# A change to a kernel

A Trainium2 kernel in raw Bass. Each change is traced through the code before it is run; then its result is given, and at the end why.

## The inputs

From the reference program:

~~~python
D_MODEL = 1024
BATCH = 1
SEQ = 256
DEPTH = 1
HEAD_DIM = 64
N_NSA_HEADS = 8
N_NSA_KV = 2
NSA_REP = N_NSA_HEADS // N_NSA_KV
N_FOX_HEADS = 4
N_SB_HEADS = 4
D_NSA = N_NSA_HEADS * HEAD_DIM
D_FOX = N_FOX_HEADS * HEAD_DIM
D_SB = N_SB_HEADS * HEAD_DIM
D_MIX = D_NSA + D_FOX + D_SB
N_NSA_BRANCH = 3
CMP_LEN = 32
CMP_STRIDE = 16
CMP_HIDDEN = 128
SEL_LEN = 64
SEL_TOPK = 16
WINDOW = 512
Q_BLOCK = 128
N_EXPERTS = 32
TOP_K = 4
D_EXPERT = D_MODEL
SWIGLU_LIMIT = 7.0
SWIGLU_ALPHA = 1.702
MOE_BLOCK = 256
DEEPNORM_ALPHA = (2 * DEPTH) ** 0.25
DEEPNORM_BETA = (8 * DEPTH) ** -0.25
LN_EPS = 1e-5
RMS_EPS = 1e-6
NEG_INF = -1e30
FORGET_BIAS_INIT = 3.0
COL_NSA_Q = D_NSA
COL_NSA_KV = N_NSA_BRANCH * 2 * N_NSA_KV * HEAD_DIM
COL_NSA_GATE = N_NSA_BRANCH * N_NSA_HEADS
COL_FOX_QKV = 3 * D_FOX
COL_FOX_F = N_FOX_HEADS
COL_SB_QKV = 3 * D_SB
OFF_NSA_KV = COL_NSA_Q
OFF_NSA_GATE = OFF_NSA_KV + COL_NSA_KV
OFF_FOX_QKV = OFF_NSA_GATE + COL_NSA_GATE
F32 = jnp.float32
~~~

The reference program's inputs, by name, type and shape:

~~~text
x: float32 [1, 256, 1024]
w_in: float32 [1, 1024, 2844]
b_in: float32 [1, 2844]
cmp_pos_k: float32 [1, 32, 64]
cmp_pos_v: float32 [1, 32, 64]
cmp_w1_k: float32 [1, 2048, 128]
cmp_w2_k: float32 [1, 128, 64]
cmp_w1_v: float32 [1, 2048, 128]
cmp_w2_v: float32 [1, 128, 64]
g_out: float32 [1, 1024]
w_out: float32 [1, 1024, 1024]
ln1_g: float32 [1, 1024]
ln1_b: float32 [1, 1024]
router_w: float32 [1, 1024, 32]
router_b: float32 [1, 32]
w_gate_up: float32 [1, 32, 1024, 2048]
b_gate_up: float32 [1, 32, 2048]
w_down: float32 [1, 32, 1024, 1024]
b_down: float32 [1, 32, 1024]
ln2_g: float32 [1, 1024]
ln2_b: float32 [1, 1024]
~~~

## The kernel

This version passes the check below. Parts that the changes do not touch are left out, as marked.

~~~python
from contextlib import ExitStack
import concourse.bass as bass
from concourse import mybir
ALU = mybir.AluOpType
ACT = mybir.ActivationFunctionType
AX = mybir.AxisListType
F32 = mybir.dt.float32
BF16 = mybir.dt.bfloat16
U32 = mybir.dt.uint32
I32 = mybir.dt.int32
P = 128
TOKENS = 256
TB = TOKENS // P
D = 1024
KT = D // P
DH = 64
CMP_LEN, CMP_STRIDE, CMP_BLOCKS = 32, 16, 16
N_EXPERTS = 32
TOP_K = 4
PAIRS = N_EXPERTS // 2
IN_ORDER = 3
SLOTS = 64
XSLOTS = 32
MAX_EXTRA = (TOKENS - SLOTS) // XSLOTS
EXPERTS_PADDED = N_EXPERTS + 2
GU_CHUNKS = 4
DN_CHUNKS = 4
assert KT == 2 * GU_CHUNKS == 2 * DN_CHUNKS
ALPHA = 2.0 ** 0.25
SCALE = DH ** -0.5
LN_EPS, RMS_EPS = 1e-5, 1e-6
LIMIT, SWIGLU_ALPHA = 7.0, 1.702
MASKED = -1e30
NOT_ROUTED = -4096.0
N_ROWS, G_OUT_COL = 57, 49
GELU_C = 0.7978845608028654
C_Q, C_KC, C_VC, C_KS, C_VS, C_KW, C_VW, C_GATE = 0, 512, 640, 768, 896, 1024, 1152, 1280
C_FQ, C_FK, C_FV, C_FF, C_BQ, C_BK, C_BV, D_IN = 1304, 1560, 1816, 2072, 2076, 2332, 2588, 2844
V_SEL, V_WIN, V_GATE, V_FOX, V_F, V_SB, V_COLS = 0, 128, 256, 280, 536, 540, 796
W_IN_GROUPS = [(C_KC, C_KS), (C_KS, C_FQ), (0, C_KC), (C_FQ, C_FV), (C_FV, C_BQ), (C_BQ, C_BV), (C_BV, D_IN)]
def slope(head):
    return 2.0 ** (-8.0 * (head + 1) / 8)
def hybrid_layer(nc, x, w_in, b_in, pos_k, pos_v, w1_k, w2_k, w1_v, w2_v, g_out, w_out, ln1_g, ln1_b,
                 router_w, router_b, w_gu, b_gu, w_dn, b_dn, ln2_g, ln2_b, out):
    with ExitStack() as ctx:
        def sb(name, cols, dt=F32):
            return ctx.enter_context(nc.sbuf_tensor(name, [P, cols], dt))
        def sem(name):
            return ctx.enter_context(nc.semaphore(name))
        GU = KT * 2 * D
        WB = sb("WB", 2 * GU + KT * D)
# ... lines 52 to 63 left out
        def w_cols(grp, k, c, n):
            a = W_IN_GROUPS[grp][0]
            return w_in_g[grp][:, k, c - a:c - a + n]
        wo_sb = dn_slot
        def carver(region):
            at = [0]
            def take(cols, **shape):
                a = region[:, at[0]:at[0] + cols]
                at[0] += cols
                if shape:
                    names = " ".join(shape)
                    a = a.rearrange(f"p ({names}) -> p {names}", **shape)
                return a
            return take
        X = sb("X", TB * D)
# ... lines 79 to 100 left out
        ysb = take(1024, n=2, d=512)
# ... lines 102 to 105 left out
        CTx = take(TB * P, b=TB, t=P)
# ... lines 107 to 109 left out
        CT = take(TB * P, b=TB, t=P)
# ... lines 111 to 119 left out
        K = sb("K", 1202)
        take = carver(K[:, :])
        ident = take(P)
# ... lines 123 to 126 left out
        lg = take(TB * N_EXPERTS, b=TB, e=N_EXPERTS)
# ... lines 128 to 140 left out
        before = take(2 * P)
# ... lines 142 to 146 left out
        QUARTER = GU // GU_CHUNKS
# ... lines 148 to 160 left out
        V = take(TB * V_COLS, b=TB, c=V_COLS)
# ... lines 162 to 165 left out
        L = [take(768) for _ in range(3)]
        PT = [take(768) for _ in range(2)]
# ... lines 168 to 173 left out
        VCZ = take(512, h=8, d=DH)
# ... lines 175 to 206 left out
        lt = take(TB * 4, b=TB, h=4)
        ncq = take(TB * 4, b=TB, h=4)
        cmx = take(16)
        csm = take(16)
        ones1 = take(1)
        PB = [ctx.enter_context(nc.psum_tensor(f"PB{i}", [P, 512], F32)) for i in range(8)]
        names = """x_in smalls rows_ld rows_ps bv_ld w1ld wo_ld ln_ld ln2_ld bdn_ld bgu_ld cst zer xt_ps xt_sb proj
        ev_dve ev_act kvp_ok g_in g_exp hid hid_dve hid_act hidt hidt_sb kcv kcv_sb csc cexp_in cexp pc pct
        pct_sb logf lf_act clq clq_sb fb_ps fb_ok tables masks sc ttr exp scaled pts pta ptb pv oscaled
        ssq_acc zs zcp sps zmk spm incl arg aexp ssqm rms_in rms_p op ymix lnstat lnp x1ok x1t x1tsb lgt
        route ract rsum cntp routed xin ysb_ok ysb_dv clip cur cse xclip xcur wt_ps xa ohs oht ga
        xg_ok guc g_ok sig act at actT dn_used ct ct_sb comb xoh xga xxg xct xctd xgu gu xguc xdnc xgok xsig
        xact xat xactT xyd fout outd v_self a_self p_self lgp lgc foldok nx_ok wts_ok ctxz ysbz ctz xgs xgt""".split()
        s = {n: sem("s_" + n) for n in names}
        s_win = [sem(f"s_win{i}") for i in range(len(W_IN_GROUPS))]
        s_gul = [[sem(f"s_gul{e}{c}") for c in range(GU_CHUNKS)] for e in range(2)]
        s_dnl = [[sem(f"s_dnl{e}{c}") for c in range(DN_CHUNKS)] for e in range(2)]
        block = ctx.enter_context(nc.Block())
        feat = [("kc", C_KC, 0), ("vc", C_VC, 0), ("ks", C_KS, 1), ("kw", C_KW, 1),
                ("q0", 0, 2), ("q1", 1, 2), ("q2", 2, 2), ("q3", 3, 2),
                ("fq0", C_FQ, 3), ("fq1", C_FQ + P, 3), ("fk0", C_FK, 3), ("fk1", C_FK + P, 3),
                ("bq0", C_BQ, 5), ("bq1", C_BQ + P, 5), ("bk0", C_BK, 5), ("bk1", C_BK + P, 5)]
        toks = {"vs": (C_VS, 128, V_SEL, 1), "vw": (C_VW, 152, V_WIN, 1), "vf": (C_FV, 260, V_FOX, 4),
                "vb": (C_BV, 256, V_SB, 6)}
        early = ["kc", "vc", "ks", "kw", "vw.0", "vw.1", "q0", "q1", "q2", "q3", "vs.0", "vs.1"]
        late = ["fq0", "fq1", "fk0", "fk1", "vf.0", "vf.1", "bq0", "bq1", "bk0", "bk1", "vb.0", "vb.1"]
        outputs = early + late
        NL = len(outputs) - 2
# ... lines 235 to 248 left out
        NU = len(units)
        NSA = 8
# ... lines 251 to 257 left out
        def need(eng, what):
            n, v = ready[what]
            eng.wait_ge(s[n], v)
        def chain(eng, name):
            n = [0]
            def link(ins):
                n[0] += 1
                ins.then_inc(s[name], 1)
                eng.wait_ge(s[name], n[0])
            return link
        @block.sync
        def _(sp_):
# ... lines 270 to 293 left out
            def load_gu(i, par, c):
                kk = KT // GU_CHUNKS
                src = gu_v[2 * i + par] if isinstance(i, int) else gu_v[bass.ds(2 * i + par, 1)].rearrange("e p h m n -> (e p) h m n")
                sp.dma_start(gu_slot[par][:, kk * c:kk * c + kk, :], src[:, c // 2, 2 * (c % 2):2 * (c % 2) + 2, :]).then_inc(s_gul[par][c], 16)
            def load_dn(i, par, c):
                kk = KT // DN_CHUNKS
                src = dn_v[2 * i + par] if isinstance(i, int) else dn_v[bass.ds(2 * i + par, 1)].rearrange("e p h m n -> (e p) h m n")
                sp.dma_start(dn_slot[:, kk * c:kk * c + kk, :], src[:, c // 2, 2 * (c % 2):2 * (c % 2) + 2, :]).then_inc(s_dnl[par][c], 16)
            def count_extra_blocks(e):
                n = sp.value_load(nx[0:1, e:e + 1] if isinstance(e, int) else nx[0:1, bass.ds(e, 1)], min_val=0, max_val=MAX_EXTRA)
                sp.reg_add(xcount, xcount, n)
            def use_by_extra_blocks(c):
                return sp.snap(sp.snap(xcount, min_val=0, max_val=96) * 4 + (c + 1), min_val=1, max_val=4 * 97)
# ... lines 307 to 335 left out
            for c in range(DN_CHUNKS):
                load_dn(0, 0, c)
            sp.wait_ge(s["nx_ok"], 1)
            def next_gu(i, par):
                for c in range(GU_CHUNKS):
                    xc = use_by_extra_blocks(c)
                    sp.wait_ge(s["guc"], i * (2 * GU_CHUNKS) + (par * GU_CHUNKS + c + 1))
                    sp.wait_ge(s["xguc"], xc)
                    load_gu(i + 1, par, c)
            def next_dn(i, par):
                for c in range(DN_CHUNKS):
                    xc = use_by_extra_blocks(c)
                    sp.wait_ge(s["dn_used"], i * (2 * DN_CHUNKS) + (par * DN_CHUNKS + c + 1))
                    sp.wait_ge(s["xdnc"], xc)
                    load_dn(i + par, 1 - par, c)
# ... lines 351 to 366 left out
            for b in range(TB):
                for h in range(2):
                    sp.wait_ge(s["fout"], 2 * b + h + 1)
                    sp.dma_start(out[0, P * b:P * b + P, 512 * h:512 * h + 512], yf[:, b, 512 * h:512 * h + 512])\
                      .then_inc(s["outd"], 16)
            sp.wait_ge(s["outd"], 16 * 2 * TB)
        @block.gpsimd
        def _(pool):
# ... lines 375 to 384 left out
            pool.iota(dist[:, 0:P], [[1, P]], base=0, channel_multiplier=-1,
                      allow_small_or_imprecise_dtypes=True).then_inc(s["tables"], 1)
            pool.iota(dist[:, P:384], [[1, 256]], base=-P, channel_multiplier=-1,
                      allow_small_or_imprecise_dtypes=True).then_inc(s["tables"], 1)
            for t in (bqz, kv2[0], kv2[1]):
                pool.memset(t, 0.0).then_inc(s["zer"], 1)
# ... lines 391 to 396 left out
            pool.iota(iota_s, [[1, SLOTS]], base=0, channel_multiplier=0,
                      allow_small_or_imprecise_dtypes=True).then_inc(s["tables"], 1)
            link(pool.iota(pidx, [[0, SLOTS]], base=0, channel_multiplier=1, allow_small_or_imprecise_dtypes=True))
            pool.tensor_scalar(pidx[32:64, :], pidx[32:64, :], -32.0, None, ALU.add).then_inc(s["tables"], 1)
# ... lines 401 to 409 left out
            pool.iota(dc, [[-P, TB], [CMP_STRIDE, 16]], base=CMP_LEN - 1, channel_multiplier=-1,
                      allow_small_or_imprecise_dtypes=True).then_inc(s["masks"], 1)
            link(pool.memset(vmask, 1.0))
            link(sel_op(out=vmask, in_=vmask, compare_op=ALU.is_ge, fill=0.0, base=0, pattern=[[-16, 8]],
# ... lines 414 to 432 left out
                    pool.wait_ge(s["masks"], 6)
                pool.tensor_tensor(zm[j], zc[j], strict_add, ALU.add).then_inc(s["zmk"], 1)
            for g in range(3):
                pool.wait_ge(s["rms_in"], g + 1)
                pool.tensor_tensor(rms[:, 2 * g:2 * g + 2], rms[:, 2 * g:2 * g + 2], half[:, 0:2], ALU.pow)\
                    .then_inc(s["rms_p"], 1)
            def reciprocal_deviation(n):
                pool.wait_ge(s["lnstat"], n + 1)
                o = 24 + 4 * (n % 2)
                pool.tensor_tensor(st[:, o + 2:o + 3], st[:, o + 1:o + 2], half[:, 0:1], ALU.pow).then_inc(s["lnp"], 1)
            for b in range(TB):
                reciprocal_deviation(b)
            pool.wait_ge(s["x1ok"], 2 * TB)
            pool.memset(ysb, 0.0).then_inc(s["ysbz"], 1)
            for b in range(TB):
                reciprocal_deviation(TB + b)
        @block.scalar
        def _(act):
            link = chain(act, "a_self")
            for dst, src in ((w2sb[:, 0:DH], w2_k[0]), (w2sb[:, DH:2 * DH], w2_v[0]),
                             (rb, router_b[0:1, :].broadcast_to([P, N_EXPERTS]))):
                act.dma_start(dst, src).then_inc(s["smalls"], 16)
            for b in (1, 3):
                act.wait_ge(s["xt_ps"], b + 1)
                act.activation(xT[:, 2 * b:2 * b + 2, :].rearrange("p k t -> p (k t)"), PB[b][:, :], ACT.Copy)\
                   .then_inc(s["xt_sb"], 1)
            act.wait_ge(s["kvp_ok"], 1)
            act.wait_ge(s["zer"], 3)
            def bias_copy(dst, src, name, p0, p1):
                return act.activation(dst, src, ACT.Identity, bias=cols[p0:p1, bcol[name]:bcol[name] + 1])
# ... lines 463 to 485 left out
            def exps(u):
                act.wait_ge(s["ttr"], u + 1)
                l = L[u % 3]
                for c, (a, b) in enumerate(((0, 128), (128, 256), (256, 512), (512, 768))):
                    ins = act.activation(l[:, a:b], l[:, a:b], ACT.Exp, bias=nmx[u % 3][:, c:c + 1],
                                         accum_out=sm[u % 3][:, c:c + 1])
                ins.then_inc(s["exp"], 1)
            def pta(u):
                act.wait_ge(s["pts"], 2 * u + 1)
                if u >= 2:
                    act.wait_ge(s["pv"], u - 1)
                act.activation(PT[u % 2][:, 0:384], PB[4][:, 0:384], ACT.Copy).then_inc(s["pta"], 1)
            def squares(i):
                kind, r = o_order[i]
                last = {"nsa": 2 * r + 2, "fox": 9 + r, "sb": NU + 1 + r}[kind]
                act.wait_ge(s["pv"], last)
                ps = PB[6 + i % 2][:, 0:256]
                g = {"nsa": 0, "fox": 1, "sb": 2}[kind]
                first = r == 0
                if not first:
                    act.wait_ge(s["ssq_acc"], sum(1 for k, rr_ in o_order[:i] if rr_ > 0))
                link(act.activation(ssq[:, g, :] if first else sq, ps, ACT.Square))
                act.activation(oT[:, i, :], ps, ACT.Copy, scale=cols[:, G_OUT_COL + i:G_OUT_COL + i + 1]).then_inc(s["oscaled"], 1)
            for t in range(NSA + 3):
                if t < NSA:
                    exps(t)
                if t == 1:
                    act.wait_ge(s["pct"], 1)
                    act.activation(PcT, PB[5][:, 0:256], ACT.Copy).then_inc(s["pct_sb"], 1)
                if 2 <= t < NSA + 2:
                    pta(t - 2)
# ... lines 517 to 542 left out
                squares(i)
            act.wait_ge(s["op"], 12)
            act.dma_start(bgu[0:N_EXPERTS, :], b_gu[0]).then_inc(s["bgu_ld"], 16)
            act.dma_start(bgu[32:32 + N_EXPERTS, 0:D], b_gu[0][:, D:2 * D]).then_inc(s["bgu_ld"], 16)
            for b in range(TB):
                for h in range(2):
                    act.wait_ge(s["x1t"], 2 * b + h + 1)
                    act.activation(x1T[:, 4 * h:4 * h + 4, P * b:P * b + P],
                                   PB[x1t_bank(b, h)][:, :].rearrange("p (k t) -> p k t", k=4), ACT.Copy)\
                       .then_inc(s["x1tsb"], 1)
                act.wait_ge(s["lgp"], b + 1)
                act.activation(lgT[:, b, :], PB[b][:, 0:P], ACT.Copy).then_inc(s["lgc"], 1)
            act.wait_ge(s["ysbz"], 1)
            act.dma_start(ysb[0:N_EXPERTS, :, :], b_dn[0].rearrange("e (h d) -> e h d", h=2)).then_inc(s["bdn_ld"], 16)
            for b in range(TB):
                act.wait_ge(s["ract"], b + 1)
                act.activation(lg[:, b, :], lg[:, b, :], ACT.Exp).then_inc(s["rsum"], 1)
            def slots_to_sbuf(h, bank, n):
                act.wait_ge(s["ga"], n)
                act.activation(xg[:, 4 * h:4 * h + 4, :].rearrange("p k s -> p (k s)"), PB[bank][:, :], ACT.Copy)\
                   .then_inc(s["xg_ok"], 1)
            slots_to_sbuf(0, 6, 1)
            slots_to_sbuf(1, 7, 2)
            xcount = act.alloc_register("act_extra_blocks")
            act.reg_mov(xcount, 0)
            def extra_slots():
                act.reg_add(xcount, xcount, 1)
                xc = act.snap(xcount, min_val=1, max_val=96)
                act.wait_ge(s["xga"], xc)
                act.activation(xrows, PB[4][:, 0:256], ACT.Copy).then_inc(s["xgs"], 1)
                act.wait_ge(s["xgt"], xc)
                act.activation(yx[:, 0:KT * XSLOTS], PB[4][:, 256:512], ACT.Copy).then_inc(s["xxg"], 1)
            def extra_sigmoid():
                act.wait_ge(s["xgok"], act.snap(xcount, min_val=1, max_val=96))
                act.activation(act_x[0:64, :], gt[0:64, :], ACT.Gelu_apprx_sigmoid).then_inc(s["xsig"], 1)
            def extra_act_copy():
                xc = act.snap(xcount, min_val=1, max_val=96)
                act.wait_ge(s["xct"], xc)
                act.activation(CTx[:, :, :].rearrange("p b t -> p (b t)"), PB[7][:, 0:256], ACT.Copy)\
                   .then_inc(s["xctd"], 1)
                act.wait_ge(s["xat"], xc)
                act.activation(actTx[:, :, :].rearrange("p c s -> p (c s)"), PB[6][:, 0:256], ACT.Copy)\
                   .then_inc(s["xactT"], 1)
            def extra_outputs():
                act.wait_ge(s["xdnc"], act.snap(act.snap(xcount, min_val=0, max_val=96) * 4 + DN_CHUNKS, min_val=1, max_val=4 * 97))
                act.activation(yx, PB[6][:, :], ACT.Copy).then_inc(s["xyd"], 1)
            def sigmoid(n):
                act.wait_ge(s["g_ok"], n)
                act.activation(act_sb, gt, ACT.Gelu_apprx_sigmoid).then_inc(s["sig"], 1)
            def act_columns(bank, n):
                act.wait_ge(s["at"], n)
                act.activation(actT[:, :, :].rearrange("p c s -> p (c s)"), PB[bank][:, :], ACT.Copy)\
                   .then_inc(s["actT"], 1)
            def combine_weights(n):
                act.wait_ge(s["ct"], n)
                act.wait_ge(s["comb"], n)
                act.activation(CT[:, :, :].rearrange("p b t -> p (b t)"), PB[6][:, 0:256], ACT.Copy)\
                   .then_inc(s["ct_sb"], 1)
            def expert_output(e, n):
                act.wait_ge(s["dn_used"], n * DN_CHUNKS)
                act.activation(ysb[64 * e:64 * e + 64, 1, :], PB[7][64:128, :], ACT.Copy).then_inc(s["ysb_ok"], 1)
            def extra_blocks(t):
                n = act.value_load(nx[0:1, t:t + 1] if isinstance(t, int) else nx[0:1, bass.ds(t, 1)], min_val=0,
                                   max_val=MAX_EXTRA)
                with act.If(n > 0):
                    with act.Fori(0, n):
                        extra_slots()
                        extra_sigmoid()
                        extra_act_copy()
                        extra_outputs()
                act.nop()
            act.wait_ge(s["wt_ps"], 1)
            act.wait_ge(s["ctz"], 1)
            act.activation(CT[0:N_EXPERTS, :, :].rearrange("p b t -> p (b t)"), PB[7][0:N_EXPERTS, 0:256],
                           ACT.Copy).then_inc(s["ysb_ok"], 1)
            sigmoid(1)
            act.wait_ge(s["nx_ok"], 1)
            extra_blocks(0)
            act_columns(5, 1)
            combine_weights(1)
            expert_output(0, 1)
            with act.Fori(0, PAIRS - 1) as i:
                sigmoid(2 * i + 2)
                slots_to_sbuf(0, 6, 2 * i + 3)
                act_columns(5, 2 * i + 2)
                slots_to_sbuf(1, 4, 2 * i + 4)
                extra_blocks(2 * i + 1)
# ... lines 630 to 641 left out
            act.wait_ge(s["ct"], PAIRS + 1)
            act.activation(CT_last[:, :, :].rearrange("p b t -> p (b t)"), PB[6][:, 0:256], ACT.Copy).then_inc(s["ct_sb"], 1)
            sigmoid(N_EXPERTS)
            act_columns(5, N_EXPERTS)
            extra_blocks(N_EXPERTS - 1)
            act.wait_ge(s["dn_used"], N_EXPERTS * DN_CHUNKS)
            act.activation(y_last[64:128, :], PB[7][64:128, :], ACT.Copy).then_inc(s["ysb_ok"], 1)
        @block.tensor
        def _(pe):
            mm_, tr = pe.matmul, pe.transpose
            def every_fourth(a, m):
                return a.rearrange("p (q m) -> p m q", m=4)[:, m, :]
            def mm(o, l, r, start, stop):
                return mm_(o, l, r, start=start, stop=stop, skip_group_check=True)
# ... lines 656 to 663 left out
            pe.wait_ge(s["rows_ld"], 16 * 8)
            tr(PB[7][:, 0:N_ROWS], rows[0:N_ROWS, :], ident[0:N_ROWS, 0:N_ROWS]).then_inc(s["rows_ps"], 1)
            pe.wait_ge(s["xt_sb"], 4)
            def project(n):
# ... lines 668 to 703 left out
            pe.wait_ge(s["hid_dve"], 2)
            tr(PB[5][:, 0:64], hx[0:64, :], ident[0:64, 0:64]).then_inc(s["hidt"], 1)
            project(9)
            pe.wait_ge(s["hidt_sb"], 1)
            pe.wait_ge(s["smalls"], 48)
            mm(PB[6][0:64, 0:32], w2sb[:, 0:DH], hidT[:, 0:32], True, True)
            mm(PB[6][64:128, 0:32], w2sb[:, 0:DH], hidT[:, 0:32], True, True)
            mm(PB[7][:, 0:DH], hidV, w2sb[:, DH:2 * DH], True, True).then_inc(s["kcv"], 1)
            project(10)
            pe.wait_ge(s["kcv_sb"], 1)
# ... lines 714 to 763 left out
            def gate_sums():
                pe.wait_ge(s["logf"], 1)
                pe.wait_ge(s["tables"], 11)
                pe.wait_ge(s["ttr"], NSA)
                mm(PB[3][:, 0:4], le_ones[:, 0:P], lf[:, 0, :], True, True)
                mm(PB[3][:, 4:8], le_ones[:, P:256], lf[:, 0, :], False, False)
                mm(PB[3][:, 4:8], le_ones[:, 0:P], lf[:, 1, :], False, True).then_inc(s["clq"], 1)
            def gate_rows():
                pe.wait_ge(s["clq_sb"], 1)
                pe.wait_ge(s["logf"], 3)
                for h in range(4):
                    ps = PB[2 + h // 2][:, 256 * (h % 2):256 * (h % 2) + 256]
                    mm(ps, lfb[:, 0, h, :], le_ones, h % 2 == 0, False)
                    ins = mm(ps[:, P:256], lfb[:, 1, h, :], le_ones[:, 0:P], False, True)
                ins.then_inc(s["fb_ps"], 1)
# ... lines 779 to 796 left out
            def sb_scores(j):
                mm(PB[0][:, 0:256], bk[:, j, P:256], bqz[:, j, :, P:256], True, True)
                mm(PB[1][:, :], bk[:, j, 0:P], bqz[:, j, :, :], True, True).then_inc(s["zs"], 1)
            def sb_sums(j):
                pe.wait_ge(s["spm"], j + 1)
                v0 = PB[2 * j + 1][:, :].rearrange("p (h t) -> p h t", h=2)
                mm(PB[2 * j + 1][:, :], neg_ge, sp[j][:, 0:512], True, False)
                mm(v0[:, :, P:256], le_ones[:, P:256], sp[j][:, 512:768], False, True)
                mm(PB[2 * j][:, 0:256], neg_ge, sp[j][:, 512:768], True, True).then_inc(s["incl"], 1)
            def sb_values(j):
                i = 6 + j
                pe.wait_ge(s["oscaled"], i - 1)
                pe.wait_ge(s["aexp"], j + 1)
                for h in range(2):
                    c = V_SB + P * j + DH * h
                    o = PB[6 + i % 2][64 * h:64 * h + 64, :]
                    mm(o[:, 0:256], V[:, 0, c:c + DH], zm[j][:, 256 * h:256 * h + 256], True, False)
                    ins = mm(o[:, P:256], V[:, 1, c:c + DH], zm[j][:, 512 + P * h:512 + P * h + P], False, True)
                ins.then_inc(s["pv"], 1)
            def group_squares(g):
                pe.wait_ge(s["ssq_acc"], (3, 4, 5)[g])
                if g > 0:
                    pe.wait_ge(s["rms_in"], g)
                for b in range(TB):
                    mm(PB[0][:, 2 * g + b:2 * g + b + 1], ssq[:, g, P * b:P * b + P], ones1, g == 0 and b == 0,
                       True).then_inc(s["ssqm"], 1)
# ... lines 823 to 870 left out
            pe.wait_ge(s["ln_ld"], 48)
            pe.wait_ge(s["foldok"], 1)
            for b in range(TB):
                for h in range(2):
                    pe.wait_ge(s["x1ok"], 2 * b + h + 1)
                    if b == 1 and h == 0:
                        pe.wait_ge(s["ymix"], 12)
# ... lines 878 to 885 left out
                for k in range(KT):
# ... lines 887 to 889 left out
                    ins = mm(PB[b][q:q + 32, 0:P], rw[:, k, :], x1T[:, k, P * b:P * b + P], k < 4, k >= 4)
                ins.then_inc(s["lgp"], 1)
                pe.wait_ge(s["lgc"], b + 1)
                mm(PB[b][:, 256:256 + N_EXPERTS], lgT[:, b, :], fold, True, True).then_inc(s["lgt"], 1)
            pe.wait_ge(s["route"], 1)
            mm(PB[2][:, 0:32], before[:, 0:P], msk[:, 0, :], True, False)
# ... lines 896 to 898 left out
            mm(PB[2][:, 32:64], before[:, 0:P], msk[:, 1, :], False, False)
            mm(PB[2][:, 64:96], before[:, P:256], msk[:, 1, :], False, True).then_inc(s["cntp"], 1)
            acc = lambda b, h: PB[2 * b + h]
            def gather(h, bank, parts=range(4)):
                for k in parts:
                    for b in range(TB):
                        ins = mm(PB[bank][:, P * k:P * k + P], x_sb[:, b, P * (4 * h + k):P * (4 * h + k) + P],
                                 oh[:, b, :], k == 0 and b == 0, b == TB - 1)
                if k == 3:
                    ins.then_inc(s["ga"], 1)
            def combine(parts=range(4)):
                for n in parts:
                    b, h = n // 2, n % 2
                    ins = mm(acc(b, h)[:, :], CT[:, b, :], ysb[:, h, :], False, False)
                if n == 3:
                    ins.then_inc(s["comb"], 1)
            def gate_up_chunk(c, e):
                for k in range(2 * c, 2 * c + 2):
                    for n in range(4):
                        ins = mm(PB[4 + n // 2][64 * (n % 2):64 * (n % 2) + 64, :], xg[:, k, 64 * e:64 * e + 64],
                                 gu_slot[e][:, k, 512 * n:512 * n + 512], k == 0, False)
                return ins
            def extra_gate_up_chunk(c, e):
                for k in range(2 * c, 2 * c + 2):
                    for n in range(4):
                        ins = mm(PB[6][32 * n:32 * n + 32, :], xgx[:, k % 2, k // 2, :],
                                 gu_slot[e][:, k, 512 * n:512 * n + 512], k == 0, False)
                return ins
            def gate_up_bias(e):
                for n in range(4):
                    r = 32 * (n // 2)
                    ins = mm(PB[4 + n // 2][64 * (n % 2):64 * (n % 2) + 64, :], sel[r:r + 32, e, :],
                             bgu[r:r + 32, 512 * (n % 2):512 * (n % 2) + 512], False, True)
                return ins
            def extra_gate_up_bias(e):
                for n in range(4):
                    ins = mm(PB[6][32 * n:32 * n + 32, :], sel[0:32, e, 0:XSLOTS],
                             bgu[0:32, 512 * n:512 * n + 512], False, True)
                return ins
            def gate_up(e, loaded, n):
                for c in range(GU_CHUNKS):
                    pe.wait_ge(s_gul[e][c], 16 * loaded)
                    gate_up_chunk(c, e).then_inc(s["guc"], 1)
                pe.wait_ge(s["oht"], n)
                gate_up_bias(e).then_inc(s["gu"], 1)
            def down_chunk(c):
                for k in range(2 * c, 2 * c + 2):
                    for h in range(2):
                        ins = mm(PB[7][64 * h:64 * h + 64, :], actT[:, k % 4, 64 * (k // 4):64 * (k // 4) + 64],
                                 dn_slot[:, k, 512 * h:512 * h + 512], k == 0, k == KT - 1)
                return ins
            def extra_down_chunk(c):
                for k in range(2 * c, 2 * c + 2):
                    for h in range(2):
                        r = 64 * h + 32 * (k % 2)
                        ins = mm(PB[6][r:r + 32, :], actTx[:, k % 4, 32 * (k // 4):32 * (k // 4) + 32],
                                 dn_slot[:, k, 512 * h:512 * h + 512], k < 2, k >= KT - 2)
                return ins
            def down(e, loaded, n, first=False):
                pe.wait_ge(s["actT"], n)
                if not first:
                    pe.wait_ge(s["ysb_ok"], n)
                    pe.wait_ge(s["ysb_dv"], n - 1)
                for c in range(DN_CHUNKS):
                    pe.wait_ge(s_dnl[e][c], 16 * loaded)
                    down_chunk(c).then_inc(s["dn_used"], 1)
            def act_transposes(n):
                pe.wait_ge(s["act"], n)
                for c in range(4):
                    ins = tr(PB[5][:, P * c:P * c + P], every_fourth(act_sb, c), ident)
                ins.then_inc(s["at"], 1)
            def weight_transposes():
                for b in range(TB):
                    ins = tr(PB[6][:, P * b:P * b + P], ohw[:, b, :], ident)
                ins.then_inc(s["ct"], 1)
            pe.wait_ge(s["ohs"], 1)
            gather(0, 6)
            gather(1, 7)
            def clear_outputs():
                pe.wait_ge(s["ctxz"], 1)
                pe.wait_ge(s["nx_ok"], 1)
                zeros = CTx[:, 0, :].bitcast(BF16)
                for b in range(TB):
                    for h in range(2):
                        for q in range(2):
                            mm(acc(b, h)[:, 256 * q:256 * q + 256], zeros[:, 0:P], zeros[:, 0:256], q == 0, False)
            def expert_weight_transposes():
                pe.wait_ge(s["wts_ok"], 1)
                for b in range(TB):
                    ins = tr(PB[7][0:N_EXPERTS, P * b:P * b + P], lg[:, b, :], ident)
                ins.then_inc(s["wt_ps"], 1)
            xcount = pe.alloc_register("pe_extra_blocks")
            pe.reg_mov(xcount, 0)
            def extra_gather():
                pe.reg_add(xcount, xcount, 1)
                xc = pe.snap(xcount, min_val=1, max_val=96)
                pe.wait_ge(s["xoh"], xc)
                for b in range(TB):
                    for q in range(4):
                        ins = mm(PB[4][32 * q:32 * q + 32, 0:256], ohx[:, b, :], x_sb[:, b, 256 * q:256 * q + 256],
                                 b == 0, b == TB - 1)
                ins.then_inc(s["xga"], 1)
                pe.wait_ge(s["xgs"], xc)
                for h in range(2):
                    ins = tr(PB[4][:, 256 + P * h:256 + P * h + P], xrows[:, P * h:P * h + P], ident)
                ins.then_inc(s["xgt"], 1)
                pe.wait_ge(s["xxg"], xc)
            def extra_act_transposes():
                xc = pe.snap(xcount, min_val=1, max_val=96)
                pe.wait_ge(s["xact"], pe.snap(xc + 1, min_val=2, max_val=97))
                for b in range(TB):
                    ins = tr(PB[7][:, P * b:P * b + P], ohwx[:, b, :], ident)
                ins.then_inc(s["xct"], 1)
                for c in range(4):
                    ins = tr(PB[6][:, 64 * c:64 * c + 64], every_fourth(act_x[0:64, :], c), ident[0:64, 0:64])
                ins.then_inc(s["xat"], 1)
            def extra_combine():
                xc = pe.snap(xcount, min_val=1, max_val=96)
                pe.wait_ge(s["xyd"], xc)
                for b in range(TB):
                    for h in range(2):
                        mm(acc(b, h)[:, :], CTx[64 * h:64 * h + 64, b, :], yx[64 * h:64 * h + 64, :], False, False)
            def extra_blocks(e, loaded, t, pb4_pb6_copied, copies, outputs_copied):
                count = pe.value_load(nx[0:1, t:t + 1] if isinstance(t, int) else nx[0:1, bass.ds(t, 1)], min_val=0,
                                      max_val=MAX_EXTRA)
                with pe.If(count > 0):
                    with pe.Fori(0, count):
                        pe.wait_ge(s[pb4_pb6_copied], copies)
                        extra_gather()
                        for c in range(GU_CHUNKS):
                            extra_gate_up_chunk(c, e).then_inc(s["xguc"], 1)
                        extra_gate_up_bias(e).then_inc(s["xgu"], 1)
                        pe.wait_ge(s["ysb_ok"], outputs_copied + 1)
                        if not (isinstance(outputs_copied, int) and outputs_copied == 0):
                            pe.wait_ge(s["ysb_dv"], outputs_copied)
                        extra_act_transposes()
                        xc = pe.snap(xcount, min_val=1, max_val=96)
                        pe.wait_ge(s["xctd"], xc)
                        pe.wait_ge(s["xactT"], xc)
                        for c in range(DN_CHUNKS):
                            pe.wait_ge(s_dnl[e][c], 16 * loaded)
                            extra_down_chunk(c).then_inc(s["xdnc"], 1)
                        extra_combine()
                pe.nop()
            pe.wait_ge(s["xg_ok"], 2)
            pe.wait_ge(s["bgu_ld"], 32)
            gate_up(0, 1, 1)
            expert_weight_transposes()
            clear_outputs()
            extra_blocks(0, 1, 0, "act", 1, 0)
            pe.wait_ge(s["ysb_ok"], 1)
            pe.wait_ge(s["bdn_ld"], 16)
            combine()
            act_transposes(1)
            weight_transposes()
            down(0, 1, 1, first=True)
            with pe.Fori(0, PAIRS - 1) as i:
                gate_up(1, i + 1, 2 * i + 2)
                pe.wait_ge(s["ohs"], i + 2)
                pe.wait_ge(s["ct_sb"], i + 1)
                gather(0, 6)
                pe.wait_ge(s["g_ok"], 2 * i + 2)
                gather(1, 4, range(2))
                act_transposes(2 * i + 2)
                gather(1, 4, range(2, 4))
# ... lines 1064 to 1066 left out
                gate_up(0, i + 2, 2 * i + 3)
                pe.wait_ge(s["ysb_ok"], 2 * i + 3)
                pe.wait_ge(s["ysb_dv"], 2 * i + 2)
                combine(range(3))
# ... lines 1071 to 1075 left out
            def outputs_of_30(b):
                for h in range(2):
                    mm(acc(b, h)[:, :], CT[0:64, b, :], ysb[0:64, h, :], False, False)
            def last_weight_transposes():
                pe.wait_ge(s["ohs"], PAIRS + 2)
                pe.wait_ge(s["ct_sb"], PAIRS)
                for b in range(TB):
                    ins = tr(PB[6][:, P * b:P * b + P], ohw_last[:, b, :], ident)
                ins.then_inc(s["ct"], 1)
            for c in range(GU_CHUNKS):
                pe.wait_ge(s_gul[1][c], 16 * PAIRS)
                gate_up_chunk(c, 1).then_inc(s["guc"], 1)
                if c == 0:
                    pe.wait_ge(s["ysb_ok"], N_EXPERTS)
                    pe.wait_ge(s["ysb_dv"], N_EXPERTS - 1)
                if c < 2:
# ... lines 1092 to 1103 left out
            down(1, PAIRS, N_EXPERTS)
            pe.wait_ge(s["ysb_ok"], N_EXPERTS + 1)
            pe.wait_ge(s["ysb_dv"], N_EXPERTS)
            for b in range(TB):
                for h in range(2):
                    mm(acc(b, h)[:, :], CT_last[64 * h:64 * h + 64, b, :], y_last[64 * h:64 * h + 64, :], False, True)\
                        .then_inc(s["comb"], 1)
        @block.vector
        def _(dve):
# ... lines 1113 to 1117 left out
            link(tt(fold, fold, ident[:, 64:96], ALU.add))
            tt(fold, fold, ident[:, 96:128], ALU.add).then_inc(s["foldok"], 1)
            for r in range(4):
                for g in range(2):
# ... lines 1122 to 1199 left out
            def compressed_probabilities():
                dve.wait_ge(s["cexp"], 1)
                link(dve.tensor_reduce(csm, Lc3, AX.X, ALU.add))
                link(dve.reciprocal(csm, csm))
                for b in range(TB):
                    c3 = csm[:, 8 * b:8 * b + 8].rearrange("p (r g) -> p r g", g=2)
                    ins = stt(c3, c3, avail[:, b:b + 1], gs[:, b, 0:8].rearrange("p (g r) -> p r g", g=2), ALU.mult,
                              ALU.mult)
                link(ins)
                tt(Lc3, Lc3, csm.unsqueeze(2).broadcast_to([P, 16, 16]), ALU.mult).then_inc(s["pc"], 1)
# ... lines 1210 to 1237 left out
            def ptb(u):
                dve.wait_ge(s["pts"], 2 * u + 2)
                if u >= 2:
                    dve.wait_ge(s["pv"], u - 1)
                cp(PT[u % 2][:, 384:768], PB[5][:, 0:384]).then_inc(s["ptb"], 1)
            def add_square(i):
                kind, r = o_order[i]
                if r > 0:
                    dve.wait_ge(s["oscaled"], i + 1)
                    a = ssq[:, {"nsa": 0, "fox": 1, "sb": 2}[kind], :]
                    tt(a, a, sq, ALU.add).then_inc(s["ssq_acc"], 1)
                    dve.wait_ge(s["ssq_acc"], sum(1 for _, q in o_order[:i + 1] if q > 0))
# ... lines 1250 to 1280 left out
            def copy_sb_scores(j):
                dve.wait_ge(s["zs"], j + 1)
                cp(zc[j][:, 512:768], PB[0][:, 0:256])
                cp(zc[j][:, 0:512], PB[1][:, :]).then_inc(s["zcp"], 1)
            def softplus(j):
                dve.wait_ge(s["sps"], j + 1)
                dve.wait_ge(s["zmk"], j + 1)
                link(stt(sp[j], zc[j], 0.0, sp[j], ALU.max, ALU.add))
                tt(sp[j], sp[j], strict_01, ALU.mult).then_inc(s["spm"], 1)
            def sb_exponent(j):
                dve.wait_ge(s["incl"], j + 1)
                tt(zm[j][:, 512:768], zm[j][:, 512:768], PB[2 * j][:, 0:256], ALU.add)
                tt(zm[j][:, 0:512], zm[j][:, 0:512], PB[2 * j + 1][:, :], ALU.add).then_inc(s["arg"], 1)
# ... lines 1294 to 1307 left out
            def mean_square(g):
                dve.wait_ge(s["ssqm"], 2 * g + 2)
                ts(rms[:, 2 * g:2 * g + 2], PB[0][:, 2 * g:2 * g + 2], 1.0 / (512, 256, 256)[g], RMS_EPS, ALU.mult,
                   ALU.add).then_inc(s["rms_in"], 1)
            def add_mixed(n):
                g, b, h = op_order[n]
                dve.wait_ge(s["op"], n + 1)
                dve.wait_ge(s["rms_p"], g + 1)
                if n > 0:
                    dve.wait_ge(s["ymix"], n)
                yh = y[:, b, 512 * h:512 * h + 512]
                stt(yh, PB[op_bank[n]][:, :], rms[:, 2 * g + b:2 * g + b + 1], yh, ALU.mult, ALU.add)\
                    .then_inc(s["ymix"], 1)
# ... lines 1321 to 1332 left out
            def half_stats(v, b, h):
                return dve.bn_stats(st[:, 12 * b + 6 * h:12 * b + 6 * h + 6], v[:, b, 512 * h:512 * h + 512])
            def by_rows(a):
                return a.rearrange("p (m q) -> p q m", q=P)
            def in_order(a):
                return a.rearrange("p (q m) -> p q m", q=P)
# ... lines 1339 to 1351 left out
            for b in range(TB):
# ... lines 1353 to 1359 left out
                for ins in norm(y, b, b + 1, lng, lnb, x_sb, "ln_ld", by_rows, in_order):
                    ins.then_inc(s["x1ok"], 1)
            def route(b):
                dve.wait_ge(s["lgt"], b + 1)
                link(tt(lg[:, b, :], PB[b][:, 256:256 + N_EXPERTS], rb, ALU.add))
                link(dve.max(m8[:, b, :], lg[:, b, :]))
                link(dve.max_index(idx8[:, 8 * b:8 * b + 8], m8[:, b, :], lg[:, b, :]))
                link(cp(idx4f[:, 4 * b:4 * b + 4], idx8[:, 8 * b:8 * b + 4]))
                link(tt(oh4[:, b, :, :], iota_s[:, 0:N_EXPERTS].unsqueeze(2).broadcast_to([P, N_EXPERTS, 4]),
                        idx4f[:, 4 * b:4 * b + 4].unsqueeze(1).broadcast_to([P, N_EXPERTS, 4]), ALU.is_equal))
                dve.tensor_reduce(msk[:, b, :], oh4[:, b, :, :], AX.X, ALU.add).then_inc(s["route"], 1)
                ts(lg[:, b, :], lg[:, b, :], m8[:, b, 0:1], None, ALU.subtract).then_inc(s["ract"], 1)
            dve.wait_ge(s["x1ok"], 2 * TB)
            route(0)
            dve.memset(CTx, 0.0).then_inc(s["ctxz"], 1)
            dve.memset(posm[:, N_EXPERTS:, :], NOT_ROUTED)
            dve.memset(wts[:, N_EXPERTS:, :], 0.0)
            dve.memset(ecnt[:, 0:1], 0.0)
            link(dve.memset(ecnt[:, 1:2], 1.0))
            route(1)
            dve.wait_ge(s["cntp"], 1)
            dve.wait_ge(s["route"], 2)
            pm = posm[:, 0:N_EXPERTS, :].rearrange("p e b -> p b e")
            link(stt(pm, PB[2][:, 0:2 * N_EXPERTS].rearrange("p (b e) -> p b e", b=TB), -NOT_ROUTED, msk, ALU.add, ALU.mult))
            ts(pm, pm, NOT_ROUTED, None, ALU.add).then_inc(s["routed"], 1)
            dve.wait_ge(s["routed"], 1)
            tt(oh.rearrange("p b (e s) -> p b e s", e=2), iota_s.unsqueeze(1).unsqueeze(1).broadcast_to([P, TB, 2, SLOTS]),
# ... lines 1387 to 1391 left out
            for j in range(1, MAX_EXTRA):
                dst = nx[:, 0:N_EXPERTS] if j == MAX_EXTRA - 1 else n_sum[j % 2]
                ins = stt(dst, count, float(SLOTS + XSLOTS * j), n_sum[(j - 1) % 2], ALU.is_gt, ALU.add)
                if j < MAX_EXTRA - 1:
                    link(ins)
            ins.then_inc(s["nx_ok"], 1)
            for b in range(TB):
                dve.wait_ge(s["rsum"], b + 1)
                link(dve.tensor_tensor_reduce(lg[:, b, :], lg[:, b, :], msk[:, b, :], 1.0, 0.0, ALU.mult, ALU.add,
                                              row1[:, b:b + 1]))
                link(dve.reciprocal(row1[:, b:b + 1], row1[:, b:b + 1]))
                link(ts(lg[:, b, :], lg[:, b, :], row1[:, b:b + 1], None, ALU.mult))
                ins = cp(wts[:, 0:N_EXPERTS, b], lg[:, b, :])
                if b == 0:
                    link(ins)
            ins.then_inc(s["wts_ok"], 1)
            dve.memset(CT, 0.0).then_inc(s["ctz"], 1)
            dve.wait_ge(s["wts_ok"], 1)
            def one_hots(step):
                ins = None
                for e in range(2):
                    for b in range(TB):
                        pc, wc = curp[:, 2 * e + b:2 * e + b + 1], curw[:, 2 * e + b:2 * e + b + 1]
                        ts(oh[:, b, 64 * e:64 * e + 64], iota_s, pc, None, ALU.is_equal)
                        ins = ts(ohw[:, b, 64 * e:64 * e + 64], iota_s, pc, wc, ALU.is_equal, ALU.mult)
                ins.then_inc(s["ohs"], 1)
            def expert_rows(e):
                ts(sel[:, e, :], pidx, ecnt[:, e:e + 1], None, ALU.is_equal).then_inc(s["oht"], 1)
            def next_expert_rows(e, n):
                ts(ecnt[:, e:e + 1], ecnt[:, e:e + 1], 2.0, None, ALU.add).then_inc(s["cse"], 1)
                dve.wait_ge(s["cse"], n)
                expert_rows(e)
            for e in range(2):
                for b in range(TB):
                    ins = ts(ohw[:, b, 64 * e:64 * e + 64], iota_s, posm[:, e, b:b + 1], wts[:, e, b:b + 1],
                             ALU.is_equal, ALU.mult)
            ins.then_inc(s["xact"], 1)
            expert_rows(0)
            expert_rows(1)
            def activations(gate, up, rows, a, g_ok, clip, sig, done, count):
                g, u, a = gt[0:rows, :], ut[0:rows, :], a[0:rows, :]
                ts(g, gate, LIMIT, None, ALU.min).then_inc(s[g_ok], 1)
                ts(u, up, LIMIT, -LIMIT, ALU.min, ALU.max).then_inc(s[clip], 1)
                dve.wait_ge(s[clip], count)
                dve.wait_ge(s[sig], count)
                stt(a, u, 1.0, a, ALU.add, ALU.mult).then_inc(s[done], 1)
# ... lines 1438 to 1455 left out
            def extra_activations(E1):
                xc = dve.snap(xcount, min_val=1, max_val=96)
                dve.wait_ge(s["act"], E1)
                dve.wait_ge(s["xact"], xc)
                dve.wait_ge(s["xgu"], xc)
                activations(PB[6][0:64, :], PB[6][64:128, :], 2 * XSLOTS, act_x, "xgok", "xclip", "xsig", "xact", xc)
            def expert_activations(n):
                dve.wait_ge(s["gu"], n)
                activations(PB[4][:, :], PB[5][:, :], P, act_sb, "g_ok", "clip", "sig", "act", n)
            def expert_output(e, n):
                dve.wait_ge(s["dn_used"], n * DN_CHUNKS)
                cp(ysb[64 * e:64 * e + 64, 0, :], PB[7][0:64, :]).then_inc(s["ysb_dv"], 1)
            def extra_count(t):
                return dve.value_load(nx[0:1, t:t + 1] if isinstance(t, int) else nx[0:1, bass.ds(t, 1)], min_val=0,
                                      max_val=MAX_EXTRA)
            def first_extra_slots(t):
                at = (lambda a: a[:, t:t + 1, :]) if isinstance(t, int) else (lambda a: a[:, bass.ds(t, 1), :])
                n = extra_count(t)
                with dve.If(n > 0):
                    ts(curx, at(posm).rearrange("p e b -> p (e b)"), -float(SLOTS - XSLOTS), None, ALU.add)
                    cp(xw, at(wts).rearrange("p e b -> p (e b)")).then_inc(s["xin"], 1)
                    dve.reg_add(xexperts, xexperts, 1)
                    extra_one_hots()
                dve.nop()
            def extra_blocks(t, activations_done):
                n = extra_count(t)
                with dve.If(n > 0):
                    extra_activations(activations_done)
                dve.nop()
                with dve.If(n > 1):
                    with dve.Fori(1, n):
                        extra_one_hots()
                        extra_activations(activations_done)
                dve.nop()
            def next_one_hots(i):
                cp(curp, posm[:, 2:4, :].rearrange("p e b -> p (e b)") if isinstance(i, int) else
                   posm[:, bass.ds(2 * i + 2, 2), :].rearrange("p e b -> p (e b)"))
                cp(curw, wts[:, 2:4, :].rearrange("p e b -> p (e b)") if isinstance(i, int) else
                   wts[:, bass.ds(2 * i + 2, 2), :].rearrange("p e b -> p (e b)")).then_inc(s["cur"], 1)
                dve.wait_ge(s["cur"], i + 1)
                dve.wait_ge(s["ct"], i + 1)
                dve.wait_ge(s["ga"], 2 * i + 2)
                one_hots(1)
# ... lines 1499 to 1526 left out
            for b in range(TB):
                o = 24 + 4 * b
                for h in range(2):
                    dve.wait_ge(s["comb"], PAIRS + 1 + 2 * b + h)
                    ins = dve.bn_stats(st[:, 12 * b + 6 * h:12 * b + 6 * h + 6], PB[2 * b + h][:, :])
                link(ins)
# ... lines 1533 to 1546 left out
_INS = ['x', 'w_in', 'b_in', 'cmp_pos_k', 'cmp_pos_v', 'cmp_w1_k', 'cmp_w2_k', 'cmp_w1_v', 'cmp_w2_v', 'g_out', 'w_out',
        'ln1_g', 'ln1_b', 'router_w', 'router_b', 'w_gate_up', 'b_gate_up', 'w_down', 'b_down', 'ln2_g', 'ln2_b']
_OUTS = [((1, 256, 1024), 'float32')]
def kernel(**inputs):
# ... lines 1551 to 1556 left out
    for name in _INS:
        a = _np.ascontiguousarray(inputs[name])
        arrays[f"in_{name}_dram"] = a
        args.append(nc.dram_tensor(f"in_{name}_dram", a.shape, _mybir.dt.from_np(a.dtype), kind="ExternalInput").ap())
    for i, (shape, dtype) in enumerate(_OUTS):
        dt = _mybir.dt.from_np(_np.dtype(dtype))
        args.append(nc.dram_tensor(f"out_{i}_dram", shape, dt, kind="ExternalOutput").ap())
# ... lines 1564 to 1567 left out
~~~

## The check

Each version is built for the chip and then run in the instruction-level simulator with its race detector on. The run must end, and the outputs must be finite and agree with the reference within bounds. A version can fail by a data race, a semaphore race, a deadlock, NaN or inf, wrong values, a read of memory that it has not written, or a refusal by the build. The simulator fills memory that was never written with NaN and refuses most reads of bytes that still belong to an earlier tile.

## Change 1, to the kernel above

~~~diff
--- before.py
+++ after.py
@@ -216,7 +216,7 @@
         ssq_acc zs zcp sps zmk spm incl arg aexp ssqm rms_in rms_p op ymix lnstat lnp x1ok x1t x1tsb lgt
         route ract rsum cntp routed xin ysb_ok ysb_dv clip cur cse xclip xcur wt_ps xa ohs oht ga
         xg_ok guc g_ok sig act at actT dn_used ct ct_sb comb xoh xga xxg xct xctd xgu gu xguc xdnc xgok xsig
-        xact xat xactT xyd fout outd v_self a_self p_self lgp lgc foldok nx_ok wts_ok ctxz ysbz ctz xgs xgt""".split()
+        xact xat xactT xyd fout outd v_self a_self p_self lgp lgc foldok nx_ok wts_ok xgs xgt""".split()
         s = {n: sem("s_" + n) for n in names}
         s_win = [sem(f"s_win{i}") for i in range(len(W_IN_GROUPS))]
         s_gul = [[sem(f"s_gul{e}{c}") for c in range(GU_CHUNKS)] for e in range(2)]
@@ -442,8 +442,6 @@
                 pool.tensor_tensor(st[:, o + 2:o + 3], st[:, o + 1:o + 2], half[:, 0:1], ALU.pow).then_inc(s["lnp"], 1)
             for b in range(TB):
                 reciprocal_deviation(b)
-            pool.wait_ge(s["x1ok"], 2 * TB)
-            pool.memset(ysb, 0.0).then_inc(s["ysbz"], 1)
             for b in range(TB):
                 reciprocal_deviation(TB + b)
         @block.scalar
@@ -552,8 +550,10 @@
                        .then_inc(s["x1tsb"], 1)
                 act.wait_ge(s["lgp"], b + 1)
                 act.activation(lgT[:, b, :], PB[b][:, 0:P], ACT.Copy).then_inc(s["lgc"], 1)
-            act.wait_ge(s["ysbz"], 1)
-            act.dma_start(ysb[0:N_EXPERTS, :, :], b_dn[0].rearrange("e (h d) -> e h d", h=2)).then_inc(s["bdn_ld"], 16)
+            act.wait_ge(s["x1ok"], 2 * TB)
+            for r in range(4):
+                h = r % 2
+                act.dma_start(ysb[32 * r:32 * r + 32, h, :], b_dn[0][:, 512 * h:512 * h + 512]).then_inc(s["bdn_ld"], 16)
             for b in range(TB):
                 act.wait_ge(s["ract"], b + 1)
                 act.activation(lg[:, b, :], lg[:, b, :], ACT.Exp).then_inc(s["rsum"], 1)
@@ -612,9 +612,7 @@
                         extra_outputs()
                 act.nop()
             act.wait_ge(s["wt_ps"], 1)
-            act.wait_ge(s["ctz"], 1)
-            act.activation(CT[0:N_EXPERTS, :, :].rearrange("p b t -> p (b t)"), PB[7][0:N_EXPERTS, 0:256],
-                           ACT.Copy).then_inc(s["ysb_ok"], 1)
+            act.activation(CT[:, 0, :], PB[7][:, 0:P], ACT.Copy).then_inc(s["ysb_ok"], 1)
             sigmoid(1)
             act.wait_ge(s["nx_ok"], 1)
             extra_blocks(0)
@@ -974,19 +972,16 @@
             pe.wait_ge(s["ohs"], 1)
             gather(0, 6)
             gather(1, 7)
-            def clear_outputs():
-                pe.wait_ge(s["ctxz"], 1)
-                pe.wait_ge(s["nx_ok"], 1)
-                zeros = CTx[:, 0, :].bitcast(BF16)
-                for b in range(TB):
-                    for h in range(2):
-                        for q in range(2):
-                            mm(acc(b, h)[:, 256 * q:256 * q + 256], zeros[:, 0:P], zeros[:, 0:256], q == 0, False)
             def expert_weight_transposes():
                 pe.wait_ge(s["wts_ok"], 1)
-                for b in range(TB):
-                    ins = tr(PB[7][0:N_EXPERTS, P * b:P * b + P], lg[:, b, :], ident)
+                for r in range(4):
+                    ins = mm(PB[7][32 * r:32 * r + 32, 0:P], lg[:, r // 2, :], ident, True, True)
                 ins.then_inc(s["wt_ps"], 1)
+            def expert_biases():
+                pe.wait_ge(s["nx_ok"], 1)
+                for r in range(4):
+                    b, h = r // 2, r % 2
+                    mm(acc(b, h)[:, :], CT[32 * r:32 * r + 32, 0, :], ysb[32 * r:32 * r + 32, h, :], True, False)
             xcount = pe.alloc_register("pe_extra_blocks")
             pe.reg_mov(xcount, 0)
             def extra_gather():
@@ -1040,15 +1035,14 @@
                             extra_down_chunk(c).then_inc(s["xdnc"], 1)
                         extra_combine()
                 pe.nop()
+            expert_weight_transposes()
             pe.wait_ge(s["xg_ok"], 2)
             pe.wait_ge(s["bgu_ld"], 32)
             gate_up(0, 1, 1)
-            expert_weight_transposes()
-            clear_outputs()
+            pe.wait_ge(s["ysb_ok"], 1)
+            pe.wait_ge(s["bdn_ld"], 64)
+            expert_biases()
             extra_blocks(0, 1, 0, "act", 1, 0)
-            pe.wait_ge(s["ysb_ok"], 1)
-            pe.wait_ge(s["bdn_ld"], 16)
-            combine()
             act_transposes(1)
             weight_transposes()
             down(0, 1, 1, first=True)
@@ -1371,7 +1365,6 @@
                 ts(lg[:, b, :], lg[:, b, :], m8[:, b, 0:1], None, ALU.subtract).then_inc(s["ract"], 1)
             dve.wait_ge(s["x1ok"], 2 * TB)
             route(0)
-            dve.memset(CTx, 0.0).then_inc(s["ctxz"], 1)
             dve.memset(posm[:, N_EXPERTS:, :], NOT_ROUTED)
             dve.memset(wts[:, N_EXPERTS:, :], 0.0)
             dve.memset(ecnt[:, 0:1], 0.0)
@@ -1405,7 +1398,6 @@
                 if b == 0:
                     link(ins)
             ins.then_inc(s["wts_ok"], 1)
-            dve.memset(CT, 0.0).then_inc(s["ctz"], 1)
             dve.wait_ge(s["wts_ok"], 1)
             def one_hots(step):
                 ins = None
~~~

### Trace

1. The diff, in order.
- Names: `ctxz`, `ysbz` and `ctz` go.
- Pool: the wait on `x1ok` and the memset of `ysb` (`ysbz`) go.
- ACT: a wait on `x1ok` 4, then four DMAs of 32 rows into `ysb`, each adding 16 to `bdn_ld`.
- ACT: the copy `CT[0:32]` from 256 columns of PB[7] becomes `CT[:, 0, :]` from `PB[7][:, 0:P]`; the `ctz` wait goes.
- PE: `clear_outputs` goes. `expert_weight_transposes` becomes four matmuls into `PB[7][32r:32r+32, 0:128]`. `expert_biases` is new: four matmuls into PB[0..3].
- PE order: `expert_weight_transposes()` moves ahead of `pe.wait_ge(s["xg_ok"], 2)`; the biases run before `extra_blocks(0, ...)`; the first `combine()` goes; `bdn_ld` 16 becomes 64.
- DVE: the memsets of `CTx` and `CT` go.

2. Removed names. `ctxz` was incremented by the DVE memset and waited on in `clear_outputs`; `ysbz` was the pool memset and one ACT wait; `ctz` was the DVE memset and one ACT wait. In the printed lines both sides of each are gone together. This closes.

3. `ysb` load. r = 0: rows 0-31, half 0. r = 1: rows 32-63, half 1. r = 2: rows 64-95, half 0. r = 3: rows 96-127, half 1. Source `b_dn[0][:, 512h:512h+512]` is 32 by 512, and so is each destination. Four DMAs of 16 make 64. The only wait asks for all 64, so no partial count is trusted. The old memset waited on `x1ok` 4, and ACT now waits on the same value before the first write. The bias matmul r reads exactly rows 32r to 32r+31 of half r % 2, so every byte read is written.

4. Bias arithmetic. Matmul r of the weights computes `lg[:, r // 2, :].T @ ident`, giving 32 experts by 128 tokens at partitions 32r. ACT copies all 128 partitions to `CT[:, 0, :]`. The bias matmul r uses `CT[32r:32r+32, 0, :]` as lhsT, with b = r // 2 and h = r % 2, so `acc(b, h)` receives block b's weights times half h of the bias. K = 32 at start partitions 0, 32, 64 and 96 gives four row tiles, which write four different banks, PB[0] to PB[3]. Different row tiles in one bank would be the danger the Trainium skill's PSUM page describes; here no bank is shared. The weight matmuls are different column tiles in one bank, with disjoint quadrants, which that page allows.

5. Accumulation. `start=True` over 512 columns and 128 partitions sets each bank's values and bits, so later `False` matmuls add. The clear is no longer needed. PB[0], PB[1] and PB[2] were read by DVE in `route` and in the `cntp` use, both before `nx_ok`, which `expert_biases` awaits. This closes.

6. `CT` and `CTx` without memsets. Does anything read `CT[:, 1, :]` before a writer? The removed `combine()` was the early reader; the biases read only block 0. `combine_weights` writes all 256 columns next. `CTx` is read as `CTx` only in `extra_combine`, after `xctd`, whose copy writes all 256 columns. Both close.

7. The moved PB[7] write. PE order is now:
`gather(0, 6)`, `gather(1, 7)`, `pe.wait_ge(s["wts_ok"], 1)`, then `mm(PB[7][32 * r:32 * r + 32, 0:P], ...)`.
`gather(1, 7)` fills PB[7] columns 0-511 and brings `ga` to 2. ACT runs `slots_to_sbuf(1, 7, 2)`: it waits `ga` 2, reads `PB[7][:, :]` and increments `xg_ok` to 2. Formerly PE passed `xg_ok` 2 before touching PB[7] again. Does `wts_ok` stand in for it? `wts_ok` comes from DVE after `rsum` 2. ACT issues the two `rsum` activations before either `slots_to_sbuf`, so `rsum` 2 says nothing about the later copy. DVE's printed lines between `route(1)` and `wts_ok` wait on `cntp`, `route`, `routed` and `rsum`, and never on `xg_ok`. Lines 1387 to 1391 are left out; they lie before the `nx_ok` increment, and no order is assumed from them.

8. That access in numbers. ACT reads columns 0-127 of PB[7] on all 128 partitions; PE writes the same columns on the same partitions. PE can pass `wts_ok` while ACT is still copying bank 6 for `xg_ok` 1, or reading bank 7. Nothing printed orders the write after the read. It is a write-after-read race and a bank collision between PE and ACT. If the write lands first, slots for k = 0 of half 1 also become router weights.

9. Counts on `comb`. `combine(parts)` increments `comb` once, at n == 3. The removed call gave 1. `expert_biases` has no `then_inc`. ACT's `combine_weights(1)` executes `act.wait_ge(s["comb"], 1)` before incrementing `ct_sb`. PE, after `down(0, 1, 1, first=True)`, enters trip 0: `gate_up(1, 1, 2)`, `ohs` 2, then `pe.wait_ge(s["ct_sb"], 1)`. PE's next `comb` increment lies after that wait. So ACT waits for `comb` 1, and PE for `ct_sb` 1: a cycle. The final counts confirm the missing one: DVE's first final wait is 17, the old run giving 1 + 15 + 1, and the new one only 16. This is a certain hang if the run gets that far.

10. `ysb_ok`. ACT still gives 1 at the copy, PE waits for 1 before the biases, and `extra_blocks(0...)` asks `outputs_copied + 1` = 1. ACT's copy waits `wt_ps`, which PE issues earlier without needing ACT's copy. No extra cycle arises here.

11. Ranking. Two faults stand: the unordered PB[7] reuse right after the gathers, and the `comb` hang before the loop's first gather. The PB[7] access comes well before expert 0's gate-up, so a detector working on ordering meets it first. The hang follows only if that race goes unreported. The forecast is a data race on PB[7], between the ACT copy of the gathered slots and PE's weight matmuls, with the deadlock second.

Verdict before the run: it fails with a data race (chance of passing: 2 in 100).

### Result

The version failed with a data race.

~~~text
PsumBankConflict: PSUM bank conflict (core 0): Activation READ(PB7) and the earlier PE WRITE(PB7) both use PSUM bank 7, partitions 0-31, and nothing orders them: the earlier instruction is PE instruction #558 and engine Activation is only synchronized with PE instructions through #557.
Prior Instruction I-2011 :  PE Matmult wait:S[s_wts_ok]>=1 out=[dt.float32@PB7_set:[[512, 32], [1, 128]]] in=[dt.float32@K_set:[[1202, 128], [1, 128]], dt.float32@K_set+392:[[1202, 128], [1, 32]]] start_tensor_calc=True stop_tensor_calc=True tile_size=(128, 32) tile_position=(0, 0) 
Current Instruction I-1006 : ACT Activation wait:S[s_ga]>=2 out=[dt.float32@S2_set+512:[[6656, 128], [1, 512]]] in=[dt.float32@PB7_set:[[512, 128], [1, 512]], 0, 1, 0] func=ActivationFunctionType.Copy  update:S[s_xg_ok]++1
~~~

## Trying a fix

Steps 7 and 8 found this: PE #558 (I-2011, weight matmul r = 0, after `wts_ok`) and ACT I-1006 (`slots_to_sbuf(1, 7, 2)`, after `ga` 2) meet in PB7; Activation knows PE only through #557. Step 9's missing `comb` increment needs mending too.

~~~diff
--- before.py
+++ after.py
@@ -982,5 +982,6 @@
                 for r in range(4):
                     b, h = r // 2, r % 2
-                    mm(acc(b, h)[:, :], CT[32 * r:32 * r + 32, 0, :], ysb[32 * r:32 * r + 32, h, :], True, False)
+                    ins = mm(acc(b, h)[:, :], CT[32 * r:32 * r + 32, 0, :], ysb[32 * r:32 * r + 32, h, :], True, False)
+                ins.then_inc(s["comb"], 1)
             xcount = pe.alloc_register("pe_extra_blocks")
             pe.reg_mov(xcount, 0)
@@ -1036,6 +1037,6 @@
                         extra_combine()
                 pe.nop()
+            pe.wait_ge(s["xg_ok"], 2)
             expert_weight_transposes()
-            pe.wait_ge(s["xg_ok"], 2)
             pe.wait_ge(s["bgu_ld"], 32)
             gate_up(0, 1, 1)
~~~

`xg_ok` 2 puts the PB7 write after the copy's read, and neither `xg_ok` nor `wts_ok` needs `wt_ps`, so no cycle arises. The last bias matmul restores `comb` 1 before `combine_weights(1)` overwrites `CT`, and the final count is 17 again. What remains is a use in left-out lines of the memory under `ysb`, `CT` or `CTx`, or a left-out wait on `comb`; that is likely a small risk. Chance of passing: 88 in 100.

The patched version passed the check.

The run confirms that the patched version passes the simulator's check; it was not run on a chip. The patch cures the PB[7] fault: the matmuls now follow ACT's read. It gives up the place ahead of the `xg_ok` wait, which the change had chosen; by the printed order the old place after `gate_up(0, 1, 1)` would do too, though that version was not run. No run tested the `comb` hunk alone, and the forecast's "17 again" rests on left-out loop lines.

## Why change 1 failed

Each reuse of a quadrant of a PSUM bank needs an order after the earlier reads there by other engines, and a wait supplies it only if its increment is ordered after those reads. Before the change, `pe.wait_ge(s["xg_ok"], 2)` and `gate_up` stood ahead of the transposes.

The fault is real on a chip: gathered slots could be overwritten, and the Trainium skill's PSUM page says that two engines on one bank and quadrant at once raise `PSUM_COLLISION`, with wrong data in colliding reads.

The trace in hindsight. The forecast was right, and step 7 decided it: `wts_ok` does not stand in for `xg_ok` 2. Step 9's cycle between `comb` 1 and `ct_sb` 1 follows from the printed code, but that hang was never run: the race was reported first, and the patched version mends both. Its total of 16 against 17 assumes one `comb` increment per loop trip, whose last part is in left-out lines; the cycle does not need it. Step 6's "only in `extra_combine`" also rests partly on left-out lines. Step 5 closes without naming PB[3], or ACT's reads of PB[0] and PB[1], which PE's own waits on `lgc` cover. The first result left steps 5 and 6 untested; the patched version passed with those parts unchanged, apart from the added `comb` increment.

To carry over. When a block that writes a PSUM bank is moved ahead of a wait, check whether that wait was what ordered the bank's previous reader on another engine, and whether the block's remaining wait implies that read is done. When a call is removed, list the semaphore increments that it carried.
